# A change to a kernel

A Trainium2 kernel in Tile. Each change is traced through the code before it is run; then its result is given, and at the end why.

## The inputs

From the reference program:

~~~python
D_MODEL = 1024
BATCH = 1
SEQ = 512
DEPTH = 1
CHUNK = 64
Q_BLOCK = 128
MLA_HEADS = 8
MLA_NOPE = 64
MLA_ROPE = 32
MLA_QK = MLA_NOPE + MLA_ROPE
MLA_V = 64
Q_LORA = 256
KV_LORA = 128
ROPE_BASE = 10000.0
CA_HEADS = 8
CA_HEAD_DIM = 64
LEFT_CHUNKS = 8
BAND = (LEFT_CHUNKS + 1) * CHUNK
MAX_REL = 256
MLA_WIDTH = MLA_HEADS * MLA_V
CA_WIDTH = CA_HEADS * CA_HEAD_DIM
IN_WIDTHS = (Q_LORA, KV_LORA, MLA_ROPE, CA_WIDTH, CA_WIDTH, CA_WIDTH, D_MODEL, D_MODEL)
IN_WIDTH = Q_LORA + KV_LORA + MLA_ROPE + 3 * CA_WIDTH + 2 * D_MODEL
N_GROUPS = 4
EXPERTS_PER_GROUP = 8
N_EXPERTS = N_GROUPS * EXPERTS_PER_GROUP
TOP_K = 2
EXPERT_FF = 256
NORM_EPS = 1e-6
NEG_INF = -1e30
N_MOD = 6
DEPTH_2 = 2
N_HEADS = 8
HEAD_DIM = D_MODEL // N_HEADS
IDX_HEADS = 8
IDX_DIM = 64
IDX_TOPK_MAX = 256
N_KV_GROUPS = 2
HEADS_PER_GROUP = N_HEADS // N_KV_GROUPS
CMP_LEN = 32
CMP_STRIDE = 16
CMP_HID = 256
SLC_BLK = 64
N_SLC_MAX = 16
WIN = 512
D_FF = 4 * D_MODEL
REL_BUCKETS = 32
Q_BLK = 128
def setup_inputs(seed=0):
    out = dict(first_inputs(seed))
    for name, value in second_inputs(seed + 1).items():
        if name != "x":
            out[name + "_2"] = value
    return out
def setup_inputs(seed=0):
    import zlib
    import numpy as np
    out = dict(_drawn_inputs(seed))
    spreads = {}
    factors = {'g_mix': 2.709,
     'g_q': 6.94,
     'g_kv': 2.857,
     'b_re': 3.14,
     'g_attn_2': 3.684,
     'g_mlp_2': 5.001,
     'a_g_q_lat_2': 4.937,
     'a_g_kv_lat_2': 8.0,
     'a_g_k_idx_2': 5.03,
     'g_kv_shared_2': 41.803,
     'cmp_pos_k_2': 5.766,
     'g_final_2': 31.525,
     'cmp_pos_v_2': 8.0}
    for name, (base, spread) in spreads.items():
        noise = np.random.default_rng([zlib.crc32(name.encode()), seed]).standard_normal(out[name].shape)
        drawn = base * np.exp(spread * noise) if base else spread * noise
        out[name] = __import__('jax').numpy.asarray(drawn.astype(out[name].dtype))
    for name, factor in factors.items():
        out[name] = (out[name] * factor).astype(out[name].dtype)
    return out
~~~

## The kernel

This version passes the check below. Parts that the changes do not touch are left out, as marked.

~~~python
import contextlib
import math
import numpy as np
import concourse.bass as bass
import concourse.tile as tile
from concourse import mybir
F32 = mybir.dt.float32
F32R = mybir.dt.float32r
I32 = mybir.dt.int32
AF = mybir.ActivationFunctionType
OP = mybir.AluOpType
AX = mybir.AxisListType
T = 512
D = 1024
KD = 8
NEG = -1.0e30
EPS = 1e-6
Y_OVER = 2048
Y_LAST = 1792
Y_ROWS = 2176
# ... lines 21 to 24 left out
class Kern:
# ... lines 26 to 28 left out
        self.A = A
# ... lines 30 to 35 left out
    def mm(self, ps, l, r, start, stop):
        return self.nc.tensor.matmul(ps, lhsT=l, rhs=r, start=start, stop=stop)
# ... lines 38 to 41 left out
    def split(self, src, hi, lo, scale=None, pool=False):
        nc = self.nc
        if scale is None:
            nc.scalar.copy(hi, src)
        else:
            nc.scalar.activation(out=hi, in_=src, func=AF.Copy, scale=scale)
        if pool:
            return nc.gpsimd.tensor_tensor(out=lo, in0=src, in1=fv(hi), op=OP.subtract)
        if scale is None:
            return nc.vector.tensor_tensor(out=lo, in0=src, in1=fv(hi), op=OP.subtract)
        return nc.vector.scalar_tensor_tensor(out=lo, in0=src, scalar=scale, in1=fv(hi), op0=OP.mult, op1=OP.subtract)
# ... lines 53 to 59 left out
        self.split(raw, hi, lo, pool=pool)
# ... lines 61 to 63 left out
    def wraw(self, name, c):
        src = self.A[name][c]
# ... lines 66 to 68 left out
    def bank(self, tag, shape=(128, T)):
        pool = {"mm": self.pmm, "s": self.pss, "t": self.pst, "o": self.pso}[tag]
        return pool.tile(list(shape), F32, tag=tag, name=tag)
# ... lines 72 to 95 left out
        for _ in self.proj_gen(*a, **kw):
# ... lines 97 to 114 left out
        ps = self.bank("o", (128, 4 * len(sqs)))
# ... lines 116 to 119 left out
    def nat_rstd(self, ps, n, exp=False):
# ... lines 121 to 136 left out
    def square(self, acc, src, rows=128, scale=1.0, pool=False):
# ... lines 138 to 151 left out
        st = Ctx()
        st.gain, st.both, st.acc, st.acc2, st.xh, st.xl = gain, both, None, None, [], []
# ... lines 154 to 156 left out
        st, x = self.nx, self.xT[:, k]
# ... lines 158 to 161 left out
        st.acc = self.square(st.acc, x)
# ... lines 163 to 165 left out
        st = self.nx
        st.nat = self.nat_rstd(self.sums([st.acc]), D, exp)
# ... lines 168 to 192 left out
    def transp(self, i, p):
        nc = self.nc
        n = 128 * (i + 1)
        ps = self.pst.tile([128, T], F32, tag="t", name="t")
# ... lines 197 to 199 left out
        pt = self.ph.tile([128, T], F32, tag="pt", name="pt", bufs=4)
        self.copy(pt[:, :n], ps[:, :n])
        return pt
    def copy(self, out, in_):
        self.cpi += 1
        if self.cpi % 3 == 0 and not self.act_copies:
            self.nc.vector.tensor_copy(out, in_)
        else:
            self.nc.scalar.copy(out, in_)
# ... lines 209 to 229 left out
    def run(self):
        tc, nc, A = self.tc, self.nc, self.A
# ... lines 232 to 250 left out
    def pools(self, ctx):
# ... lines 252 to 255 left out
        self.small = pool("small", 4)
# ... lines 257 to 262 left out
        self.ydr = pool("dram", 1, space=bass.MemoryType.DRAM).tile([Y_ROWS, D], F32, name="ydr")
    def phase(self, name):
        return self.tc.tile_pool(name=name, bufs=1)
    def X(self, name, dt=F32):
        return self.ar.tile([128, T], dt, tag="x", name=name, bufs=40)
    def XS(self, name, n, dt=F32):
        return [self.X(f"{name}{i}", dt) for i in range(n)]
    def O(self, name, dt=F32):
# ... lines 271 to 273 left out
    def P(self, tag, bufs, dt=F32):
        return self.ph.tile([128, T], dt, tag=tag, name=tag, bufs=bufs)
    def setup(self):
        nc, A, c = self.nc, self.A, self.const
        self.ident = c.tile([128, 128], F32, name="ident")
# ... lines 279 to 290 left out
    def trig(self):
        nc, A = self.nc, self.A
# ... lines 293 to 312 left out
    def warm(self, n):
        ps = self.bank("o", (128, 128))
        for _ in range(n):
            last = self.mm(ps, self.ones, self.ones, True, True)
# ... lines 317 to 337 left out
    def start(self):
        nc, A = self.nc, self.A
# ... lines 340 to 352 left out
        with self.phase("start") as self.ph:
# ... lines 354 to 380 left out
            for k in range(KD):
# ... lines 382 to 388 left out
                ins = nc.gpsimd.tensor_scalar(hf, xs[k], A1[:, k:k + 1], mod[:, k:k + 1], op0=OP.mult, op1=OP.add)
# ... lines 390 to 398 left out
    def pair_steps(self, prep, evac, at=1, lag=1):
# ... lines 400 to 424 left out
    def block1_mixer(self):
        nc, A = self.nc, self.A
# ... lines 427 to 432 left out
        with self.phase("mla") as self.ph:
# ... lines 434 to 452 left out
            self.split(kt[64:96], krh[64:96], krl[64:96])
# ... lines 454 to 457 left out
            def values(c):
                hi, lo = self.wload("w_vb", c)
                for t in range(4):
                    s = slice(128 * t, 128 * t + 128)
                    for kk in range(2):
                        k = 2 * c + kk
                        self.mm3(pv[t], hh[k][:, s], hl[k][:, s], hi[:, kk], lo[:, kk], k == 0, k == KD - 1)
            values(0)
            ps = self.sums([sqk, sqq])
            nat = self.small.tile([128, 8], F32, tag="nat8", name="nat8")
            v = self.small.tile([128, 8], F32, tag="v8", name="v8")
# ... lines 469 to 474 left out
            self.split(self.wraw("w_ukv", 0), wk, wkl)
            wk, wkl = wk[:, 0], wkl[:, 0]
            nc.vector.scalar_tensor_tensor(out=lat, in0=lat, scalar=gkv, in1=rk, op0=OP.mult, op1=OP.mult)
            self.split(lat, lath[2], latl[2])
            values(2)
            scale = 96.0 ** -0.5
            mq = self.X("mq")
            nc.vector.tensor_scalar(mq[0:64], rq[0:64], scale, None, op0=OP.mult)
            nc.vector.scalar_tensor_tensor(out=mq[R], in0=tr[R], scalar=scale, in1=rq[R], op0=OP.mult, op1=OP.mult)
            values(3)
            for t in range(4):
                nc.scalar.copy(vb[t], pv[t])
            va = self.XS("va", 4)
            for t in range(4):
# ... lines 489 to 491 left out
                nc.scalar.copy(va[t], ps)
# ... lines 493 to 495 left out
            kbuf = [(self.X("kh", F32R), self.X("kl", F32R)) for _ in range(3)]
            kbuf.append((self.P("kh", 1, F32R), self.P("kl", 1, F32R)))
            for pair in kbuf:
                for dst, src in zip(pair, (krh, krl)):
                    nc.gpsimd.tensor_scalar(dst[64:96], fv(src[64:96]), 1.0, 1.0, op0=OP.mult, op1=OP.mult)
            wq, wql = [self.ph.tile([128, 2, 512], F32R, name=f"wq{j}") for j in range(2)]
            def prep(hp):
                if hp % 2 == 0:
                    self.split(self.wraw("w_uq", hp // 2), wq, wql)
# ... lines 505 to 508 left out
                for e in range(2):
                    h = 2 * hp + e
                    kh, kl = kbuf[h % 4]
                    self.split(pk[64 * e:64 * e + 64], kh[0:64], kl[0:64])
# ... lines 513 to 519 left out
                    qh, ql = self.O("qh", F32R), self.O("ql", F32R)
                    self.split(qf[0:96], qh[0:96], ql[0:96], pool=False)
# ... lines 522 to 525 left out
            def ev_in(b, ps):
                if b < 6:
                    ev_qk(b + 2, ps)
                else:
                    g = self.X("gate")
                    nc.scalar.activation(out=g, in_=ps, func=AF.Tanh, scale=0.5)
# ... lines 532 to 535 left out
            self.pair_steps(prep, lambda hp, o: nc.scalar.copy(oa[hp], o), 3)
            for _ in ada:
                pass
        ob = [self.O(f"ob{i}") for i in range(4)]
        oh, ol = [None] * 8, [None] * 8
        def split_o(i, o):
            oh[i], ol[i] = self.X("oh", F32R), self.X("ol", F32R)
            self.split(o, oh[i], ol[i])
        self.np = 6
        with self.phase("band") as self.ph:
            def prep(hp):
                qh, ql, kh, kl = [self.X("qkb", F32R) for _ in range(4)]
                self.split(qkb[:, hp], qh, ql)
                self.split(qkb[:, 4 + hp], kh, kl)
                qs, ks, vs, ms = [], [], [], []
                for e in range(2):
                    h = 2 * hp + e
                    m = self.P("ms", 4)
                    nc.sync.dma_start(m, A["rel_bias"][h])
# ... lines 555 to 563 left out
            self.pair_steps(prep, lambda hp, o: nc.scalar.copy(ob[hp], o))
            for g in self.fillers:
                for _ in g:
                    pass
        self.fillers = []
        with self.phase("mixout") as self.ph:
            self.preload("w_in", 14)
            for i, o in enumerate(oa + ob):
                split_o(i, o)
            xT = self.xT = self.R("xT")
            nc.sync.dma_start(xT, A["x"].rearrange("k p t -> p k t"))
            mh, ml = [], []
            gb = []
            def ev_gate(b, ps):
                g = self.P("gb", 2)
                nc.scalar.activation(out=g, in_=ps, func=AF.Tanh, scale=0.5)
                gb.append(g)
            for m in range(8):
# ... lines 582 to 594 left out
                mh.append(self.O("mh", F32R))
                ml.append(self.P("ml", 8, F32R))
                self.split(part[0], mh[m], ml[m], 0.5)
# ... lines 598 to 612 left out
            self.early = {}
            self.proj_tr("w_out", range(8), mh, ml, ev_out)
            logits(7)
    def first_onehot(self, is_, iota, shape, name):
        nc = self.nc
        n = shape[-1]
        v = self.ph.tile(shape, F32, tag="fo", name="fo", bufs=2)
        nc.vector.scalar_tensor_tensor(out=v, in0=is_, scalar=-64.0, in1=iota, op0=OP.mult, op1=OP.add)
        m = self.ph.tile(shape[:2], F32, tag="fm", name="fm", bufs=2)
        nc.vector.tensor_reduce(out=m, in_=v, axis=AX.X, op=OP.min)
        oh = self.ph.tile(shape, F32, tag=name, name=name, bufs=1)
        nc.vector.tensor_tensor(out=oh, in0=v, in1=m.unsqueeze(2).broadcast_to(shape), op=OP.is_equal)
        return oh
    def moe_prelude(self):
# ... lines 627 to 631 left out
        wr, ws = [self.X(n)[:, 0:288].rearrange("p (k e) -> p k e", e=36) for n in ("wrout", "wshift")]
        nc.sync.dma_start(wr, self.A["w_route"])
        br = self.vec("b_route")
        self.mul(ws, wr, mod[:, 24:32].unsqueeze(2).broadcast_to((128, KD, 36)))
        self.mul(wr, wr, a2.unsqueeze(2).broadcast_to((128, KD, 36)))
        pb = self.bank("o", (128, 36))
        for k in range(KD):
            self.mm(pb, self.ones, ws[:, k], k == 0, k == KD - 1)
# ... lines 640 to 645 left out
        for half in range(2):
            for k in range(4):
                j = 4 * half + k
                nc.gpsimd.tensor_scalar(self.dgA[half][:, 128 * k:128 * k + 128], self.ident, a2[:, j:j + 1], 1.0, op0=OP.mult, op1=OP.mult)
    def clear(self, a, b):
        for r in range(2 * a, 2 * b):
            for half in range(2):
                self.nc.sync.dma_start(self.ydr[128 * r:128 * r + 128, 512 * half:512 * half + 512], self.zero)
    def early_expert(self, e, part):
        nc = self.nc
        if part == 0:
            gu = []
            for k in range(KD):
                gu.append(self.X("we"))
                nc.sync.dma_start(gu[k], self.A["w_gu"][e, k // 2][:, k % 2])
            self.early[e] = [gu, None]
            return
        dn = [[self.O("we") for _ in range(2)] for _ in range(2)]
        for f in range(2):
            for half in range(2):
                nc.sync.dma_start(dn[f][half], self.A["w_dn"][e, f][:, 512 * half:512 * half + 512])
        self.early[e][1] = lambda f, half: dn[f][half]
    def tokens_natural(self):
        nc, tc = self.nc, self.tc
        out = self.h2n = [[[None, None] for _ in range(4)] for _ in range(2)]
        parts = [(half, t) for half in range(2) for t in range(4)]
        rn = self.nx.nat
        ps, full = [], []
        def products(n):
            half, t = parts[n]
            pt = self.bank(("mm", "mm", "s", "t", "s", "t", "s", "t")[n])
            for k in range(4):
                b = slice(128 * k, 128 * k + 128)
                self.last = self.mm(pt[:, b], self.xT[:, 4 * half + k, 128 * t:128 * t + 128], self.dgA[half][:, b], True, True)
            ps.append(pt)
        def upper(n):
            half, t = parts[n]
            out[0][t][half], out[1][t][half] = hi, _ = self.X("h2h", F32R), self.X("h2l", F32R)
            nc.scalar.activation(out=hi, in_=ps[n], func=AF.Copy, scale=rn[:, t:t + 1])
            if n in (2, 3):
                full.append(self.X("h2"))
                nc.scalar.activation(out=full[-1], in_=ps[n], func=AF.Copy, scale=rn[:, t:t + 1])
# ... lines 688 to 691 left out
        def early(n):
            with tc.issue_after(self.subs[n].ins):
                self.lower(ps[n], rn[:, n:n + 1], out[0][n][0], out[1][n][0])
        upper(0)
        early(0)
        for n in range(2, 6):
            products(n)
        with tc.issue_after(self.exps[0].ins):
# ... lines 700 to 703 left out
        with tc.issue_after(self.last.ins):
            self.warmed = self.warm(12)
        yield
        early(1)
        with tc.issue_after(self.exps[1].ins):
# ... lines 709 to 711 left out
        with tc.issue_after(self.behind.ins):
# ... lines 713 to 721 left out
    def route(self, rn, pl):
        nc, ph, st = self.nc, self.ph, self.rt
        io = self.vec("k_iota")
        tri = ph.tile([128, 128], F32, name="tri")
        nc.sync.dma_start(tri, self.A["k_tri"])
# ... lines 727 to 735 left out
        def soft(src, n, name):
            m = t4(name + "m")
            nc.vector.tensor_reduce(out=m, in_=src, axis=AX.X, op=OP.max)
            e = tl(name + "e", n)
            self.subs.append(nc.vector.tensor_tensor(out=e, in0=src, in1=bc(m, n), op=OP.subtract))
            self.exps.append(nc.scalar.activation(out=e, in_=e, func=AF.Exp))
            return e
        def total(e, name):
            z = t4(name)
            nc.vector.tensor_reduce(out=z, in_=e, axis=AX.X, op=OP.add)
            return z
        def best(e, n, name):
            mx = t4(name + "x")
            nc.vector.tensor_reduce(out=mx, in_=e, axis=AX.X, op=OP.max)
# ... lines 750 to 757 left out
        es = tl("es", 8)
        for t in range(4):
            nc.vector.tensor_tensor(out=prod[:, t], in0=el[:, t], in1=goh[:, t].unsqueeze(2).broadcast_to((128, 4, 8)), op=OP.mult)
            nc.vector.tensor_reduce(out=es[:, t], in_=prod[:, t].rearrange("p g e -> p e g"), axis=AX.X, op=OP.add)
        ee = soft(es, 8, "e")
# ... lines 763 to 768 left out
        for j, oh in enumerate((o1, o2)):
# ... lines 770 to 779 left out
        ps = self.bank("o", (128, 5, 32))
        with self.tc.issue_after(self.warmed.ins):
# ... lines 782 to 794 left out
        wts = ph.tile([128, 4, 2], F32, name="wts")
        nc.vector.tensor_tensor(out=wts[:, :, 0], in0=m1, in1=den, op=OP.mult)
        nc.vector.tensor_tensor(out=wts[:, :, 1], in0=m2, in1=den, op=OP.mult)
        cw = tl("cw", 32)
        tmp = tl("tmp32", 32)
        nc.vector.tensor_tensor(out=cw, in0=R[0], in1=bc(wts[:, :, 0], 32), op=OP.mult)
        nc.vector.tensor_tensor(out=tmp, in0=R[1], in1=bc(wts[:, :, 1], 32), op=OP.mult)
        nc.vector.tensor_tensor(out=cw, in0=cw, in1=tmp, op=OP.add)
        yield
        st.pos, st.cw = tl("pos1", 32), cw
# ... lines 805 to 816 left out
        for j, s in enumerate((1, 2, 4, 8, 16)):
# ... lines 818 to 825 left out
        nc.vector.tensor_reduce(out=ebs[:, 0:16], in_=eb, axis=AX.X, op=OP.add)
# ... lines 827 to 830 left out
        nc.vector.tensor_reduce(out=ebs[:, 16:17], in_=npair, axis=AX.X, op=OP.add)
        ids = ph.tile([1, 17], I32, name="ids")
        nc.vector.tensor_copy(ids, ebs)
        yield
        so = ph.tile([128, 32], F32, name="so")
        nc.vector.tensor_tensor(out=so, in0=cur, in1=nb, op=OP.subtract)
        nc.vector.tensor_scalar(so, so, 64.0, -64.0, op0=OP.mult, op1=OP.add)
        slot = tl("slot", 32)
        nc.vector.tensor_tensor(out=slot, in0=pos, in1=so.unsqueeze(1).broadcast_to((128, 4, 32)), op=OP.add)
# ... lines 840 to 842 left out
        oslot = ph.tile([128, 4, 2], F32, name="oslot")
        for j in range(2):
            nc.vector.tensor_tensor(out=tmp, in0=slot, in1=R[j], op=OP.mult)
            nc.vector.tensor_reduce(out=oslot[:, :, j], in_=tmp, axis=AX.X, op=OP.add)
        nc.vector.tensor_scalar(oslot, oslot, -1.0, None, op0=OP.add)
        st.oslot, st.wts, st.ids = oslot, wts, ids
        lane = ph.tile([128, 2], F32, name="lane")
        wr = ph.tile([128, 16, 3], F32, name="wrf")
        nc.vector.tensor_tensor(out=tmp.rearrange("p t n -> p (t n)"), in0=self.ident, in1=self.io, op=OP.mult)
        nc.vector.tensor_reduce(out=lane[:, 0:1], in_=tmp.rearrange("p t n -> p (t n)"), axis=AX.X, op=OP.add)
        nc.vector.tensor_scalar(lane[:, 1:2], lane[:, 0:1], 2.0, None, op0=OP.mult)
        nc.vector.tensor_scalar(wr[:, :, 0], self.io[:, 0:16], 256.0, lane[:, 1:2], op0=OP.mult, op1=OP.add)
        nc.vector.tensor_scalar(lane[64:128, 0:1], lane[64:128, 0:1], -64.0, None, op0=OP.add)
        for e in range(2):
            p = slice(64 * e, 64 * e + 64)
            nc.vector.tensor_scalar(wr[p, :, 1], cnt.rearrange("p (q e) -> p q e", e=2)[p, :, e], lane[p, 0:1], 8192.0, op0=OP.is_le, op1=OP.mult)
        nc.vector.tensor_tensor(out=wr[:, :, 0], in0=wr[:, :, 0], in1=wr[:, :, 1], op=OP.add)
        nc.vector.tensor_scalar(wr[:, :, 1], wr[:, :, 0], 1.0, None, op0=OP.add)
        st.wrow = ph.tile([128, 16, 2], I32, name="wrow")
        nc.vector.tensor_copy(st.wrow, wr[:, :, 0:2])
        row = tl("row", 32)
        nc.vector.scalar_tensor_tensor(out=row, in0=self.io[:, 0:32].unsqueeze(1).broadcast_to((128, 4, 32)), scalar=64.0, in1=pos, op0=OP.mult, op1=OP.add)
        yrow, over, hit = [ph.tile([128, 4, 2], F32, name=n) for n in ("yrow", "over", "hit")]
        for j in range(2):
            nc.vector.tensor_tensor(out=tmp, in0=row, in1=R[j], op=OP.mult)
            nc.vector.tensor_reduce(out=yrow[:, :, j], in_=tmp, axis=AX.X, op=OP.add)
        nc.vector.tensor_scalar(hit, oslot, 128.0, None, op0=OP.is_lt)
        nc.vector.scalar_tensor_tensor(out=over, in0=oslot, scalar=float(Y_OVER - Y_LAST), in1=hit, op0=OP.add, op1=OP.mult)
        nc.vector.tensor_scalar(over, over, float(Y_LAST), None, op0=OP.add)
        nc.vector.tensor_tensor(out=over, in0=over, in1=yrow, op=OP.subtract)
# ... lines 873 to 880 stand in the diff
        gu, dn = [], []
        for c in range(4):
            w = self.ph.tile([128, 2, 512], F32, tag="wm", name="wm", bufs=12)
            nc.sync.dma_start(w, self.A["w_gu"][s, c].rearrange("a p k n -> p (a k) n"))
            gu += [w[:, 0], w[:, 1]]
        for f in range(2):
            w = self.ph.tile([128, 2, 512], F32, tag="wm", name="wm", bufs=12)
            nc.sync.dma_start(w.rearrange("p h n -> p (h n)"), self.A["w_dn"][s, f].rearrange("a p n -> p (a n)"))
            dn.append(w)
        return gu, lambda f, half: dn[f][:, half]
    def up(self, st, q, load):
        nc, ph = self.nc, self.ph
        ws = [load(e) for e in st.es[q]]
        ps = self.bank("s")
        c0 = 128 * q
        for k in range(KD):
            for e in range(2):
                self.mm(ps[64 * e:64 * e + 64], st.xg[k][:, c0 + 64 * e:c0 + 64 * e + 64], ws[e][0][k], k == 0, k == KD - 1)
        hid = ph.tile([128, 256], F32, tag="hid", name="hid", bufs=2)
        nc.scalar.activation(out=hid, in_=ps[:, 0:256], func=AF.Silu)
        nc.vector.tensor_tensor(out=hid, in0=hid, in1=ps[:, 256:512], op=OP.mult)
        return ws, hid
    def down(self, st, q, ws, hid):
        nc, ph = self.nc, self.ph
        pt = self.bank("o", (128, 2, 128))
        for f in range(2):
            nc.tensor.transpose(pt[:, f], hid[:, 128 * f:128 * f + 128], self.ident)
        ht = ph.tile([128, 2, 128], F32, tag="ht", name="ht", bufs=2)
        nc.scalar.copy(ht, pt)
        yh, yl = [], []
        for half in range(2):
            py = self.bank("t")
            for f in range(2):
                for e in range(2):
                    self.mm(py[64 * e:64 * e + 64], ht[:, f, 64 * e:64 * e + 64], ws[e][1](f, half), f == 0, f == 1)
            if st.row is not None:
                y = self.X("y")
                nc.scalar.copy(y, py)
                r = st.row + 128 * q
                if st.row < Y_LAST:
                    nc.gpsimd.indirect_dma_start(out=self.ydr.rearrange("n (f d) -> (n f) d", f=2), in_=y, in_offset=None,
                                                 out_offset=bass.IndirectOffsetOnAxis(ap=self.rt.wrow[:, r // 128, half:half + 1], axis=0),
                                                 bounds_check=2 * Y_ROWS - 1, oob_is_err=False)
                else:
                    nc.scalar.dma_start(self.ydr[r:r + 128, 512 * half:512 * half + 512], y)
                continue
            h, l = [(self.O, self.X)[half](n, F32R) for n in ("yh", "yl")]
            self.split(py, h, l, st.ws[q])
            yh.append(h)
# ... lines 930 to 935 stand in the diff
            pss = [self.bank("mm", (128, 2, 256)) for _ in js]
            for e in range(2):
                for part in range(2):
                    for j, ps in zip(js, pss):
                        k = 2 * j + e
                        for t in range(4):
                            src = self.h2n[part][t][k // 4][:, 128 * (k % 4):128 * (k % 4) + 128]
                            self.mm(ps[:, e, :n], src, st.d[:, t, :n], t == 0 and part == 0, t == 3 and part == 1)
            for j, ps in zip(js, pss):
                g = self.X("xg").rearrange("p (e n) -> p e n", e=2)
                for e in range(2):
                    c = 24 + 2 * j + e
                    self.nc.scalar.activation(out=g[:, e, :n], in_=ps[:, e, :n], func=AF.Identity, bias=self.mod[:, c:c + 1])
                st.xg += [g[:, 0], g[:, 1]]
    def untranspose(self, st):
        nc = self.nc
        for q in range(len(st.es)):
            pt = self.bank("t")
            for t in range(4):
                nc.tensor.transpose(pt[:, 128 * t:128 * t + 128], st.dc[:, t, 128 * q:128 * q + 128], self.ident)
            dt = self.X("dt", F32R)
            nc.vector.tensor_scalar(dt, pt, 0.0, None, op0=OP.not_equal)
            w = self.small.tile([128, 1], F32, tag="cws", name="cws", bufs=4)
            junk = self.X("junk")
            nc.scalar.activation(out=junk, in_=pt, func=AF.Copy, accum_out=w)
            st.dts.append(dt)
            st.ws.append(w)
    def scatter(self, st, ks, done=None):
        nc = self.nc
        n = len(st.ys)
        for k in ks:
            ps = self.bank("mm")
            for i in range(n):
                for part in range(2):
                    self.mm(ps, st.ys[i][part][k // 4][:, 128 * (k % 4):128 * (k % 4) + 128], st.dts[i], i == 0 and part == 0, i == n - 1 and part == 1)
            nc.vector.scalar_tensor_tensor(out=self.xT[:, k], in0=ps, scalar=self.mod[:, 40 + k:41 + k], in1=self.xT[:, k], op0=OP.mult, op1=OP.add)
            if done:
                done(k)
    def unit(self, es, n, row):
        st = Ctx()
        st.es, st.n, st.row, st.xg, st.ys, st.dts, st.ws = es, n, row, [], [], [], []
        if n == 256:
            st.d = self.ph.tile([128, 4, n], F32R, tag="d", name="d", bufs=1)
            if row is None:
                st.dc = self.ph.tile([128, 4, n], F32, tag="dc", name="dc", bufs=1)
        else:
            st.d = self.O("d", F32R).rearrange("p (t n) -> p t n", t=4)
            if row is None:
                st.dc = self.O("dc").rearrange("p (t n) -> p t n", t=4)
        return st
    def base_unit(self, u, cuts=1):
        nc, r = self.nc, self.rt
        st = self.unit([[4 * u, 4 * u + 1], [4 * u + 2, 4 * u + 3]], 256, 256 * u if u < 7 else None)
        s4 = lambda ap: ap.rearrange("p t (e s) -> p t e s", e=4)
        f = (128, 4, 4, 64)
        fc = (128, 4 // cuts, 4, 64)
        io = self.io[:, 1:65].unsqueeze(1).unsqueeze(1).broadcast_to(fc)
        x = slice(4 * u, 4 * u + 4)
        for c in range(cuts):
            t = slice(4 // cuts * c, 4 // cuts * (c + 1))
            self.behind = nc.vector.tensor_tensor(out=s4(st.d)[:, t], in0=io, in1=r.pos[:, t, x].unsqueeze(3).broadcast_to(fc), op=OP.is_equal)
        if st.row is None:
            nc.vector.tensor_tensor(out=s4(st.dc), in0=s4(fv(st.d)), in1=r.cw[:, :, x].unsqueeze(3).broadcast_to(f), op=OP.mult)
        return st
    def over_unit(self, oslot, ids, row=None):
        nc, ph, wts = self.nc, self.ph, self.rt.wts
        es = [nc.values_load(ids[0:1, j:j + 1], engines=[mybir.EngineType.SP], min_val=0, max_val=31) for j in range(2)]
        st = self.unit([es], 128, row)
        for t in range(4):
            a = st.d[:, t, 0:128]
            if row is None:
                b = st.dc[:, t, 0:128]
                c = ph.tile([128, 128], F32, tag="oc", name="oc", bufs=2)
                for j, x in enumerate((b, c)):
                    nc.vector.tensor_scalar(x, self.io, oslot[:, t, j:j + 1], wts[:, t, j:j + 1], op0=OP.is_equal, op1=OP.mult)
                nc.vector.tensor_tensor(out=b, in0=b, in1=c, op=OP.add)
            c = ph.tile([128, 128], F32, tag="oc", name="oc", bufs=2)
# ... lines 1013 to 1039 stand in the diff
        nc.sync.dma_start(io, A["k_iota2"])
        r = self.rt = Ctx()
        self.norm_nat(exp=True)
        self.early_expert(2, 1)
        self.subs, self.exps = [], []
        nat = self.tokens_natural()
        next(nat)
        route = self.route(self.nx.nat, self.pl)
        next(route)
        next(nat)
        next(route)
        next(nat)
        while not hasattr(r, "pos"):
            next(route)
        st = self.base_unit(0, 4)
        next(nat)
        self.gather(st, range(4), True)
# ... lines 1057 to 1081 stand in the diff
        nc.vector.tensor_copy(os2, r.oslot)
        nc.vector.tensor_copy(ids2, r.ids[:, 0:16])
        with self.tc.For_i(0, n, 1):
            nc.vector.tensor_scalar(os2, os2, -128.0, None, op0=OP.add)
# ... lines 1086 to 1097 stand in the diff
        m = self.O("ms")
        self.nc.sync.dma_start(m, self.A["rel_bias_2"][h])
        self.nc.gpsimd.affine_select(out=m, in_=m, pattern=[[-1, T]], compare_op=OP.is_ge, fill=NEG, base=384, channel_multiplier=1)
        return m
    def pv(self, o, i, v, pt, start, stop):
        for j in range(i + 1):
            self.mm(o[:, 128 * i:128 * i + 128], v[j], pt[:, 128 * j:128 * j + 128], start and j == 0, stop and j == i)
    def norm_dsa(self):
        gf = self.vec("g_final")
        ga = self.vec("g_attn0")
        self.mul(ga, ga, gf)
        st = self.norm(ga, gf)
        self.gf = gf
        st.first = []
        for name, b in (("a_w_idx", 0), ("a_w_in", 0)):
            src = self.A[name][b]
            n = src.shape[2]
            raw = self.ph.tile(list(src.shape), F32, tag="wm", name="wm", bufs=12)
            self.nc.sync.dma_start(raw, src)
            w = []
            for half in range(2):
                w.append([self.X("wf", F32R)[:, 0:4 * n].rearrange("p (k n) -> p k n", k=4) for _ in range(2)])
                self.split(raw[:, 4 * half:4 * half + 4], *w[half], pool=True)
            st.first.append((self.bank("s"), n, w))
# ... lines 1122 to 1125 left out
    def dsa_first(self, k):
        st = self.nx
        for ps, n, w in st.first:
            hi, lo = w[k // 4]
            self.mm3(ps[:n], hi[:, k % 4], lo[:, k % 4], st.xh[k], st.xl[k], k == 0, k == KD - 1)
    def dsa(self):
        nc, A, xT, small = self.nc, self.A, self.xT, self.small
        st = self.nx
# ... lines 1134 to 1139 left out
        def s4(name, n=4):
            return small.tile([128, n], F32, tag=name, name=name, bufs=1)
        def ev_idx(b, ps):
            self.split(ps[0:64], kih[0:64], kil[0:64], gk[0:64])
            nc.scalar.copy(w8[0:8], ps[64:72])
            sq["k"] = self.square(None, ps[0:64], 64)
            nc.scalar.copy(kih[64:128], fv(kih[0:64]))
            nc.scalar.copy(kil[64:128], fv(kil[0:64]))
        def ev(b, ps):
            if b < 2:
                nc.scalar.activation(out=cq[b], in_=ps, func=AF.Copy, scale=gq[:, b:b + 1])
                self.split(cq[b], cqh[b], cql[b])
                sq["q"] = self.square(sq.get("q"), ps)
            else:
                nc.scalar.copy(kf, ps)
# ... lines 1155 to 1165 left out
        def factors(*parts):
            w = 4 * len(parts)
            v, f = s4("fv" + str(w), w), s4("f" + str(w), w)
            for j, (src, n) in enumerate(parts):
                nc.vector.scalar_tensor_tensor(out=v[:, 4 * j:4 * j + 4], in0=src, scalar=1.0 / n, in1=rr2, op0=OP.mult, op1=OP.mult)
# ... lines 1171 to 1175 left out
        self.dsa_first(KD - 1)
# ... lines 1177 to 1181 left out
        pt = self.bank("o", (128, 4, 8))
        for t in range(4):
            nc.tensor.transpose(pt[:, t], w8[0:8, 128 * t:128 * t + 128], self.ident[0:8, 0:8])
        nc.vector.tensor_copy(wi, pt)
# ... lines 1186 to 1188 left out
        for _ in range(3):
# ... lines 1190 to 1192 left out
        for b in range(4):
# ... lines 1194 to 1197 left out
            self.split(ps, qih[b], qil[b])
            if b == 1:
                for _ in proj:
                    pass
        ps = self.sums([sq["q"], sq["v"]])
# ... lines 1203 to 1208 left out
        def index_step(i, hp):
            n = 128 * (i + 1)
            q = slice(128 * i, 128 * i + 128)
            def a():
                ss = [self.bank("mm" if i == 1 else ("s", "t")[hp % 2]) for _ in range(2)]
                for x, k, first, last in ((qih, kih, True, False), (qih, kil, False, False), (qil, kih, False, True)):
                    for e in range(2):
                        r = slice(64 * e, 64 * e + 64)
                        self.mm(ss[e][:, :n], x[hp][r, q], k[r, :n], first, last)
# ... lines 1218 to 1236 left out
        def topk(i):
# ... lines 1238 to 1241 left out
            else:
                with self.tc.issue_after(last[i + 1].ins):
                    self.mul(sc[:, :n], sc[:, :n], rki[:, :n])
            for r in range(16):
                m8 = small.tile([128, 8], F32, tag="m8", name="m8")
# ... lines 1247 to 1251 left out
            last[i] = nc.vector.tensor_scalar(sb[:, :n], sc[:, :n], -2.0e38, NEG, op0=OP.is_gt, op1=OP.mult)
            yield
        def rounds(i, n=16):
            if i not in best:
                best[i] = topk(i)
            for _ in range(n):
                next(best[i], None)
        best, last = {}, {}
# ... lines 1260 to 1266 left out
        self.split(kf, kvh, kvl, pool=True)
        for b in range(2):
            nc.vector.scalar_tensor_tensor(out=cq[b], in0=cq[b], scalar=128.0 ** -0.5, in1=rq, op0=OP.mult, op1=OP.mult)
            cqh[b], cql[b] = self.X("cqh", F32R), self.X("cql", F32R)
            self.split(cq[b], cqh[b], cql[b])
# ... lines 1272 to 1274 left out
        def query_step(h):
            def a():
# ... lines 1277 to 1284 left out
                if h < 3:
                    self.split(pq, qh, ql)
                else:
                    f = self.P("qf", 2)
                    nc.scalar.copy(f, pq)
                    self.split(f, qh, ql, pool=True)
# ... lines 1291 to 1297 left out
            def c(pa):
                af = self.P("qf", 2)
                nc.scalar.copy(af, pa)
                qa[h] = self.X("qah", F32R), self.X("qal", F32R)
                self.split(af, *qa[h], pool=True)
            return a, b, c
        self.pipe([query_step(h) for h in range(8)], 1)
        pt = self.bank("t")
        for t in range(4):
            nc.tensor.transpose(pt[:, 128 * t:128 * t + 128], kf[:, 128 * t:128 * t + 128], self.ident)
        cn = self.X("cn")
        nc.scalar.copy(cn, pt)
# ... lines 1310 to 1313 left out
        def step(i, h, after):
# ... lines 1315 to 1326 left out
            def c(pt):
# ... lines 1328 to 1330 left out
                for j in range(i + 1):
                    self.mm(o, cnat[j], pt[:, 128 * j:128 * j + 128], j == 0, j == i)
                if h % 4 == 3:
                    x = ot[i, h // 4] = self.X("oth", F32R), self.X("otl", F32R)
                    f = self.P("qf", 2)
                    nc.scalar.copy(f, os[i])
                    self.split(f, *x, pool=True)
# ... lines 1338 to 1344 left out
        for h in range(8):
# ... lines 1346 to 1353 left out
            self.split(po, oh[h], ol[h])
        self.norm(self.vec("g_mlp0"))
        with self.tc.issue_after(last[1].ins):
            rb1 = self.bcast_rows(r1)
            for k in range(KD):
# ... lines 1359 to 1363 left out
    def mlp(self, l):
        nc, xT = self.nc, self.xT
        st = self.nx
# ... lines 1367 to 1369 left out
        else:
            xn = [[None] * 2 for _ in range(4)]
        def hook1():
            st.nat = self.nat_rstd(self.sums([st.acc]), D)
            if l == 1:
                st.rn2 = self.small.tile([128, 4], F32, tag="rn2", name="rn2")
                self.mul(st.rn2, st.nat, st.nat)
        def hook2():
# ... lines 1378 to 1382 left out
            for t in range(4):
                for half in range(2):
                    pt = self.bank("t")
                    for k in range(4):
                        nc.tensor.transpose(pt[:, 128 * k:128 * k + 128], xT[:, 4 * half + k, 128 * t:128 * t + 128], self.ident)
                    a = self.O("xn")
                    nc.scalar.copy(a, pt)
                    xn[t][half] = a
        if l == 1:
            gf = self.ph.tile([128, D], F32, name="gf")
            g = self.A["g_final_2"]
            nc.sync.dma_start(gf, bass.AP(tensor=g.tensor, offset=g.offset, ap=[[0, 128], [1, D]]))
            ss = self.small.tile([128, 8], F32, tag="ssf", name="ssf")
        def finish(t0, t1):
            n = t1 - t0
            s4 = self.small.tile([128, n], F32, tag="s4", name="s4")
            v = ss[:, 2 * t0:2 * t1].rearrange("p (t h) -> p t h", h=2)
            nc.vector.tensor_tensor(out=s4, in0=v[:, :, 0], in1=v[:, :, 1], op=OP.add)
            y = self.small.tile([128, n], F32, tag="y4", name="y4")
            self.col_rstd(s4, y, D)
            for t in range(t0, t1):
                a, b = xn[t]
                nc.scalar.activation(out=a, in_=a, func=AF.Copy, scale=y[:, t - t0:t - t0 + 1])
# ... lines 1406 to 1408 left out
        for q in range(4):
            hh, hl = [], []
            def ev_up(b, ps):
# ... lines 1412 to 1415 left out
                self.split(r, a, c)
                hh.append(a)
                hl.append(c)
            up = self.proj_gen(f"w_up{l}", range(8 * q, 8 * q + 8), xh, xl, ev_up)
            for n, _ in enumerate(up):
# ... lines 1421 to 1433 left out
            else:
                for half in range(2):
                    last = q == 3 and half == 1
                    ps = [self.bank(g) for g in "sstt"]
                    for cc in ((0,), (1,), (2, 3)) if last else ((0,), (1,), (2,), (3,)):
# ... lines 1439 to 1458 left out
    def shared_kv(self):
        nc, A, ph = self.nc, self.A, self.ph
        st = self.nx
        xh, xl = st.xh, st.xl
        raw, kh, kl = {}, {}, {}
        def ev(b, ps):
# ... lines 1465 to 1467 left out
            else:
# ... lines 1469 to 1471 left out
                self.split(f, kh[b], kl[b], pool=True)
        pos = ph.tile([128, 2, 32], F32, name="pos")
        nc.sync.dma_start(pos, A["cmp_pos"])
        self.proj_tr("w_kv", [0, 1, 2, 3], xh, xl, ev, banks=("mm", "s"), hooks=((0, self.norm_nat), (1, self.norm_rb)))
        ss = []
        for j in range(2):
            s = ph.tile([128, 32, 2, 32], F32, tag="st", name="st", bufs=2)
# ... lines 1479 to 1499 left out
        def values(j):
            w = [self.wload("w_kvv", 2 * j + c) for c in range(2)]
            for t in range(4):
                ps = self.bank("mm")
                s = slice(128 * t, 128 * t + 128)
                for k in range(KD):
                    hi, lo = w[k // 4]
                    self.mm3(ps[:, :256], xh[k][:, s], xl[k][:, s], hi[:, k % 4], lo[:, k % 4], k == 0, k == KD - 1)
                nc.scalar.activation(out=vs[t][:, 256 * j:256 * j + 256], in_=ps[:, :256], func=AF.Copy, scale=st.nat[:, t:t + 1])
        values(0)
        pt = self.bank("t", (128, 2, 128))
        for f in range(2):
            nc.tensor.transpose(pt[:, f], hc[:, 128 * f:128 * f + 128], self.ident)
        ht = ph.tile([128, 2, 128], F32, name="hct")
        nc.scalar.copy(ht, pt)
        w2 = [self.wraw("cmp_w2", j) for j in range(2)]
        values(1)
        kc = self.rbp.tile([128, 64], F32, tag="kc", name="kc", bufs=1)
        pk = self.bank("o", (128, 64))
        for f in range(2):
            self.mm(pk, w2[0][:, f], ht[:, f, 0:64], f == 0, f == 1)
# ... lines 1521 to 1533 left out
    def nsa(self, rb, kc, vc, kh, kl, vs):
        nc, A, xT, ph = self.nc, self.A, self.xT, self.ph
# ... lines 1536 to 1558 left out
        pt = self.bank("o", (128, 4, 24))
# ... lines 1560 to 1645 left out
    half = 16
# ... lines 1647 to 1742 left out
~~~

## The check

Each version is built for the chip and then run in the instruction-level simulator with its race detector on. The run must end, and the outputs must be finite and agree with the reference within bounds. A version can fail by a data race, a semaphore race, a deadlock, NaN or inf, wrong values, a read of memory that it has not written, or a refusal by the build. The simulator fills memory that was never written with NaN and refuses most reads of bytes that still belong to an earlier tile. Tile gives a tile its slot at its first write; tiles of one tag take their slots in the order in which the code first writes them, while other ready work may be reordered; a deadlock over slots is found when the kernel is built.

## Change 1, to the kernel above

~~~diff
--- before.py
+++ after.py
@@ -873,8 +873,9 @@
         nc.vector.tensor_scalar(hit, oslot, 0.0, None, op0=OP.is_ge)
         nc.vector.tensor_tensor(out=over, in0=over, in1=hit, op=OP.mult)
         nc.vector.tensor_tensor(out=yrow, in0=yrow, in1=over, op=OP.add)
-        st.yrow = ph.tile([128, 4, 2], I32, name="yrowi")
-        nc.vector.tensor_copy(st.yrow, yrow)
+        st.yrow = [ph.tile([128, 4, 2], I32, name=f"yrowi{h}") for h in range(2)]
+        for h in range(2):
+            nc.vector.tensor_scalar(st.yrow[h], yrow, 2.0, float(h), op0=OP.mult, op1=OP.add)
     def load_expert(self, e):
         nc = self.nc
         s = bass.ds(e, 1) if not isinstance(e, int) else slice(e, e + 1)
@@ -930,6 +931,41 @@
             yl.append(l)
         if yh:
             st.ys.append((yh, yl))
+    def narrow_pair(self, st):
+        nc, ph = self.nc, self.ph
+        def load(i, src):
+            w = ph.tile([128, 2, 512], F32, tag=("d", "dc")[i % 2], name="wn", bufs=1)
+            nc.sync.dma_start(w, src)
+            return w
+        ps = self.bank("s")
+        for e in range(2):
+            s = bass.ds(st.es[0][e], 1)
+            for c in range(4):
+                w = load(c, self.A["w_gu"][s, c].rearrange("a p k n -> p (a k) n"))
+                for k in range(2):
+                    self.mm(ps[64 * e:64 * e + 64], st.xg[2 * c + k][:, 64 * e:64 * e + 64], w[:, k], c == 0 and k == 0, c == 3 and k == 1)
+        hid = ph.tile([128, 256], F32, tag="hid", name="hid", bufs=2)
+        nc.scalar.activation(out=hid, in_=ps[:, 0:256], func=AF.Silu)
+        nc.vector.tensor_tensor(out=hid, in0=hid, in1=ps[:, 256:512], op=OP.mult)
+        pt = self.bank("o", (128, 2, 128))
+        for f in range(2):
+            nc.tensor.transpose(pt[:, f], hid[:, 128 * f:128 * f + 128], self.ident)
+        ht = ph.tile([128, 2, 128], F32, tag="ht", name="ht", bufs=2)
+        nc.scalar.copy(ht, pt)
+        py = [self.bank("t") for _ in range(2)]
+        for e in range(2):
+            s = bass.ds(st.es[0][e], 1)
+            for f in range(2):
+                w = load(f, self.A["w_dn"][s, f].rearrange("a p (h n) -> p (a h) n", h=2))
+                for half in range(2):
+                    self.mm(py[half][64 * e:64 * e + 64], ht[:, f, 64 * e:64 * e + 64], w[:, half], f == 0, f == 1)
+        yh, yl = [], []
+        for half in range(2):
+            h, l = [(self.O, self.X)[half](n, F32R) for n in ("yh", "yl")]
+            self.split(py[half], h, l, st.ws[0])
+            yh.append(h)
+            yl.append(l)
+        st.ys.append((yh, yl))
     def gather(self, st, parts, late=False):
         n = st.n
         for js in zip(parts[0::2], parts[1::2]) if late else ((j,) for j in parts):
@@ -1013,27 +1049,35 @@
             nc.vector.tensor_scalar(c, self.io, oslot[:, t, 0:1], None, op0=OP.is_equal)
             nc.vector.scalar_tensor_tensor(out=a, in0=self.io, scalar=oslot[:, t, 1:2], in1=c, op0=OP.is_equal, op1=OP.add)
         return st
-    def combine(self):
+    def combine(self, behind):
         nc, r = self.nc, self.rt
+        ydr = self.ydr.rearrange("n (f d) -> (n f) d", f=2)
+        mark = self.small.tile([128, 1], F32, tag="mark", name="mark", bufs=1)
+        last = nc.gpsimd.tensor_copy(mark, behind)
         zs = []
-        for t in range(4):
-            y = []
-            for j in range(2):
-                w = self.ph.tile([128, 2, 512], F32, tag="wm", name="yg", bufs=12).rearrange("p h n -> p (h n)")
-                nc.gpsimd.indirect_dma_start(out=w, out_offset=None, in_=self.ydr[:, :],
-                                             in_offset=bass.IndirectOffsetOnAxis(ap=r.yrow[:, t, j:j + 1], axis=0))
-                y.append(w)
-            nc.scalar.activation(out=y[0], in_=y[0], func=AF.Copy, scale=r.wts[:, t, 0:1])
-            nc.vector.scalar_tensor_tensor(out=y[1], in0=y[1], scalar=r.wts[:, t, 1:2], in1=y[0], op0=OP.mult, op1=OP.add)
-            zs.append(y[1])
+        for h in range(2):
+            z = []
+            for t in range(4):
+                y = []
+                for j in range(2):
+                    y.append(self.X("yg"))
+                    with self.tc.issue_after(last.ins):
+                        nc.gpsimd.indirect_dma_start(out=y[j], out_offset=None, in_=ydr,
+                                                     in_offset=bass.IndirectOffsetOnAxis(ap=r.yrow[h][:, t, j:j + 1], axis=0))
+                nc.scalar.activation(out=y[0], in_=y[0], func=AF.Copy, scale=r.wts[:, t, 0:1])
+                nc.vector.scalar_tensor_tensor(out=y[1], in0=y[1], scalar=r.wts[:, t, 1:2], in1=y[0], op0=OP.mult, op1=OP.add)
+                z.append(y[1])
+            zs.append(z)
         return zs
-    def add_combined(self, zs):
+    def add_combined(self, zs, done=None):
         nc = self.nc
         for k in range(KD):
             pt = self.bank("mm")
             for t in range(4):
-                nc.tensor.transpose(pt[:, 128 * t:128 * t + 128], zs[t][:, 128 * k:128 * k + 128], self.ident)
+                nc.tensor.transpose(pt[:, 128 * t:128 * t + 128], zs[k // 4][t][:, 128 * (k % 4):128 * (k % 4) + 128], self.ident)
             nc.vector.scalar_tensor_tensor(out=self.xT[:, k], in0=pt, scalar=self.mod[:, 40 + k:41 + k], in1=self.xT[:, k], op0=OP.mult, op1=OP.add)
+            if done:
+                done(k)
     def moe(self, done=None):
         nc, A, ph, xT = self.nc, self.A, self.ph, self.xT
         io = self.io = ph.tile([128, 128], F32, name="io128")
@@ -1057,25 +1101,21 @@
         for _ in route:
             pass
         units = [0, None] + list(range(1, 8))
-        for j, u in enumerate(units):
+        load = lambda e: self.early.pop(e) if isinstance(e, int) and e in self.early else self.load_expert(e)
+        for j, u in enumerate(units[1:] + [7]):
             m = len(st.es)
             if st.row is None:
                 self.untranspose(st)
-            nxt = None
-            if j + 1 < len(units):
-                u = units[j + 1]
-                nxt = self.over_unit(r.oslot, r.ids, Y_OVER) if u is None else self.base_unit(u)
+                break
+            nxt = self.over_unit(r.oslot, r.ids, Y_OVER) if u is None else self.base_unit(u)
             for q in range(m):
-                x = self.up(st, q, lambda e: self.early.pop(e) if isinstance(e, int) and e in self.early else self.load_expert(e))
-                if nxt is not None:
-                    self.gather(nxt, range(4 // m * q, 4 // m * (q + 1)))
+                x = self.up(st, q, load)
+                self.gather(nxt, range(4 // m * q, 4 // m * (q + 1)))
                 self.down(st, q, *x)
-                if nxt is None and q == 0:
-                    zs = self.combine()
-            prev, st = st, nxt
-            if done and j == len(units) - 2:
-                self.norm_dsa()
-        self.add_combined(zs)
+            st = nxt
+        self.down(st, 0, *self.up(st, 0, load))
+        ws = [self.load_expert(e) for e in st.es[1]]
+        behind = ws[1][0][0][:, 0:1]
         n = nc.values_load(r.ids[0:1, 16:17], min_val=0, max_val=7)
         os2 = ph.tile([128, 4, 2], F32, name="os2")
         ids2 = ph.tile([1, 16], I32, name="ids2")
@@ -1086,12 +1126,17 @@
             t = ph.tile([1, 16], I32, name="idst")
             nc.vector.tensor_copy(t[:, 0:14], ids2[:, 2:16])
             nc.vector.tensor_copy(ids2[:, 0:14], t[:, 0:14])
-            st = self.over_unit(os2, ids2)
-            self.gather(st, range(4))
-            self.untranspose(st)
-            self.down(st, 0, *self.up(st, 0, self.load_expert))
-            self.scatter(st, range(KD))
-        self.scatter(prev, range(KD), done)
+            so = self.over_unit(os2, ids2)
+            self.gather(so, range(4))
+            self.untranspose(so)
+            self.narrow_pair(so)
+            self.scatter(so, range(KD))
+        if done:
+            self.norm_dsa()
+        self.down(st, 1, *self.up(st, 1, lambda e: ws.pop(0)))
+        zs = self.combine(behind)
+        self.scatter(st, range(KD))
+        self.add_combined(zs, done)
     def mul(self, out, a, b):
         self.nc.vector.tensor_tensor(out=out, in0=a, in1=b, op=OP.mult)
     def bias_master(self, h):
~~~

### Trace

1. The hunks in order.
- `route`: `st.yrow` becomes two I32 tiles [128,4,2] holding `2*yrow + h`.
- `narrow_pair`: new. It loads weights into F32 [128,2,512] tiles of tags "d" and "dc" (bufs=1). It uses banks "s", "o", two "t", tags "hid", "ht", and O/X tiles.
- `combine(behind)`: a GpSimd copy `mark` reads `behind`. The 16 gathers go into tag "x" tiles from `ydr` viewed as [4352, 512].
- `add_combined`: index `zs[k // 4][t]`, and it now calls `done(k)`.
- `moe` loop: it runs over `units[1:] + [7]` with a break. Pair 0 of unit 7 and the loads for pair 1 come before `For_i`.
- After `For_i`: `norm_dsa`, pair 1, `combine`, `scatter`, `add_combined`.

2. Do the gather indices stay in range and match the writes? For units 0-6 `down` writes `ydr` as "(n f) d" with `wrow = 256*q + 2*lane + half` on the lanes within the expert's count, which is half `half` of row `128*q + lane`. The gather uses `2*yrow + h`, the same layout. The largest row is 2175, so the largest index is 4351 of 4352 rows. The values are integers below 2^24 and exact in fp32. Old code already wrote I32 from F32, by `tensor_copy`; here `tensor_scalar` writes a 4-byte dtype into SBUF. Each `yg` is [128,512] F32, one half row per partition.

3. The unit loop by hand. The list is [None,1,2,...,7,7].
- j=0: st is unit 0 (row 0, m=2), nxt is the overflow unit.
- j=1: st is the overflow unit (row 2048, m=1), nxt is unit 1, and `gather` covers range(0,4).
- j=4: st is unit 3, nxt is unit 4.
- j=7: st is unit 6, nxt is unit 7.
- j=8: st is unit 7 with row None, so `untranspose(st)` runs and the loop breaks.

All units are visited as before. `early` holds low-numbered experts in the printed lines, and unit 7 uses 28 to 31. `ws.pop(0)` gives expert 30, then 31, the order of `st.es[1]`. `behind` is taken before the pops, so it is column 0 of expert 31's first weight tile.

4. Are slots "d" and "dc" free inside `For_i`? Unit 7 allocates `st.d` and `st.dc` as [128,4,256], 4096 bytes each. `st.d` is last read by `gather(nxt, ...)` at j=7, and `st.dc` by `untranspose` at j=8, both before the loop. `over_unit` has n=128 and takes `self.O`, not these tags. The new tiles are 2×512×4 = 4096 bytes, so neither tag grows. `load(c)` alternates d, dc, d, dc. Each later load waits for the two matmuls on the previous tile of its tag, and those matmuls depend on nothing later. Tag "d" now holds F32R and F32 tiles. Whether the builder cares about mixed dtypes in a tag is something the Trainium skill does not say.

5. PSUM groups in `narrow_pair`. Group e=0 writes partitions 0-63 of `ps` with start at c=0,k=0 and ends before e=1 begins on 64-127. The Trainium skill, "PSUM — Partial Sum Buffer", says the start flag clears bits only for the quadrants written, so the halves are independent. `py[0]` and `py[1]` are separate live tiles of 512 fp32, one bank each, with start at f=0 and stop at f=1. Do two "t" banks exist? `ps = [self.bank(g) for g in "sstt"]` holds two at once. The `pt` of `untranspose(so)` is released by its two readers without needing `py`. All matmuls use K=128, so there are no different row tiles.

6. Tag "wm" across the loop. `load_expert` takes 6 tiles, so experts 30 and 31 hold all 12 slots from before `For_i` until `up` and `down` of pair 1 after it. Their loads wait for pair 0's tiles, which `self.down(st, 0, ...)` frees before the loop. The body no longer calls `load_expert`, so it needs no "wm" slot and cannot block on one.

7. The first "wm" write after the loop. `norm_dsa` now stands ahead of pair 1 and takes `raw` tiles of tag "wm" twice. Both wait for slots. `ws[0]` gu tile c=0 frees after the k=0,1 matmuls of `up(st, 1)`. What do those need? They need `ps = self.bank("s")`, `st.xg` and the weights.

`norm_dsa` calls `self.bank("s")` twice, but a slot is given at first write. Those writes are in `dsa_first`, reached through `done(k)` in `add_combined`, after `up`. So `up` gets "s" first, its matmuls run, and the raw loads proceed. The `wf` X tiles are written by `split(raw...)` before `yl`, `yg` in tag order. That chain runs up → raw → wf → later X writes. `up` writes no X tile, so the cycle does not close. `mark` reads `behind` and holds one gu tile only until that small copy runs.

8. Tag "x" (40 slots).
- Across the loop: unit 7's `xg` (4), `dts` (2) and pair 0's half-1 hi/lo (2) make 8. The old code held `dts` 2, `ys` 4 and the 8 `wf`.
- `h2n` (16) is live in both versions. Inside the body the printed load is lower than before.
- After the loop `h2n` is dead. Live are `wf` 8, `dts` 2, `ys` 4 and at most 16 `yg`, 30 in total. `xg` frees after `up`.
- `zs` keeps only 8, and each `y[0]` frees after its combine.
- `scatter` needs no X tile. `done(k)` builds `xh`/`xl` in lines 154-161, which are left out. The h=0 tiles free after k=3.

The printed count fits within 40.

9. Ordering of `ydr`. All writes of `down` (units 0-6 and overflow) are traced before `For_i`, and the gathers are traced after it. Tile orders them through the DRAM tile's history. Pair 1 of unit 7 goes through `scatter`, not `ydr`. Rows from `Y_LAST` on rely on `clear`, which is unchanged. `issue_after(last.ins)` adds only order edges on GpSimd, and `mark` depends on a load traced before the loop.

10. Final sums. `scatter(st)` has n=2 with `ys` in pair order 0, 1, matching `dts`. `add_combined` with k=0 reads `zs[0][t][:, 0:128]`, k=5 reads `zs[1][t][:, 128:256]`, and k=7 reads `zs[1][t][:, 384:512]`. `done(k)` follows the last update of `xT[:, k]`, and `norm_dsa` set `self.nx` before it. The body uses only `self.io`, `mod` and `h2n`. The `w_dn` rearrange gives [128,2,512] with `half` on dim 1, as in `down`.

11. Weighing. No printed line gives a certain fault. The riskiest new access is the `raw` load in `norm_dsa` waiting on a full "wm" tag. It is closed by `ps = self.bank("s")` in `up` being written before `dsa_first`, so the matmuls that free the slots can run. The remaining risks are a slot deadlock from left-out allocations of "x" or the O pool, and the mixed dtype on tag "d". The version is expected to pass.

Verdict before the run: it passes the check (chance of passing: 62 in 100).

### Result

The version passed the check.

## Why change 1 passed

A near version deadlocked:

~~~text
DeadlockException: Deadlock detected!
Tile wm_6430 (needed by I-6274, BassTileLoopBlock from kernel.py::1091) is waiting for a slot of tag 'wm' (without tag= or offset=, a tile's tag is its name) of pool 'moe' (bufs=12); all of that tag's slots are held by wm_6232, wm_6234, wm_6236, wm_6238, wm_6240, wm_6242, wm_6244, wm_6246, wm_6248, wm_6250, wm_6252, wm_6254.
If the tiles on a line above must be live at the same time, raise bufs= for their tag or give some of them another tag.
  line 1749, in kernel: with tile.TileContext(nc) as tc:
~~~

From that version to this one (the hunks that bear on the fault; one other is left out):

~~~diff
--- before.py
+++ after.py
@@ -932,4 +932,39 @@
         if yh:
             st.ys.append((yh, yl))
+    def narrow_pair(self, st):
+        nc, ph = self.nc, self.ph
+        def load(i, src):
+            w = ph.tile([128, 2, 512], F32, tag=("d", "dc")[i % 2], name="wn", bufs=1)
+            nc.sync.dma_start(w, src)
+            return w
+        ps = self.bank("s")
+        for e in range(2):
+            s = bass.ds(st.es[0][e], 1)
+            for c in range(4):
+                w = load(c, self.A["w_gu"][s, c].rearrange("a p k n -> p (a k) n"))
+                for k in range(2):
+                    self.mm(ps[64 * e:64 * e + 64], st.xg[2 * c + k][:, 64 * e:64 * e + 64], w[:, k], c == 0 and k == 0, c == 3 and k == 1)
+        hid = ph.tile([128, 256], F32, tag="hid", name="hid", bufs=2)
+        nc.scalar.activation(out=hid, in_=ps[:, 0:256], func=AF.Silu)
+        nc.vector.tensor_tensor(out=hid, in0=hid, in1=ps[:, 256:512], op=OP.mult)
+        pt = self.bank("o", (128, 2, 128))
+        for f in range(2):
+            nc.tensor.transpose(pt[:, f], hid[:, 128 * f:128 * f + 128], self.ident)
+        ht = ph.tile([128, 2, 128], F32, tag="ht", name="ht", bufs=2)
+        nc.scalar.copy(ht, pt)
+        py = [self.bank("t") for _ in range(2)]
+        for e in range(2):
+            s = bass.ds(st.es[0][e], 1)
+            for f in range(2):
+                w = load(f, self.A["w_dn"][s, f].rearrange("a p (h n) -> p (a h) n", h=2))
+                for half in range(2):
+                    self.mm(py[half][64 * e:64 * e + 64], ht[:, f, 64 * e:64 * e + 64], w[:, half], f == 0, f == 1)
+        yh, yl = [], []
+        for half in range(2):
+            h, l = [(self.O, self.X)[half](n, F32R) for n in ("yh", "yl")]
+            self.split(py[half], h, l, st.ws[0])
+            yh.append(h)
+            yl.append(l)
+        st.ys.append((yh, yl))
     def gather(self, st, parts, late=False):
         n = st.n
@@ -1097,6 +1130,8 @@
             self.gather(so, range(4))
             self.untranspose(so)
-            self.down(so, 0, *self.up(so, 0, self.load_expert))
+            self.narrow_pair(so)
             self.scatter(so, range(KD))
+        if done:
+            self.norm_dsa()
         self.down(st, 1, *self.up(st, 1, lambda e: ws.pop(0)))
         zs = self.combine(behind)
~~~

The tightest place is tag "wm", which has `bufs=12`. `load_expert` takes 4 + 2 = 6 tiles, so `ws = [self.load_expert(e) for e in st.es[1]]` holds 2 × 6 = 12 slots. Their readers are in `self.down(st, 1, *self.up(st, 1, lambda e: ws.pop(0)))` and, for one tile, also in `self.combine(behind)`, both of which the code places after `For_i`.

In the near version the loop body ran `self.down(so, 0, *self.up(so, 0, self.load_expert))`, which needs a thirteenth "wm" tile. The message states the rule: `wm_6430`, needed by the loop block `I-6274`, waits for a slot while twelve tiles hold all of them. The message gives only tile numbers, but the count matches the 12 tiles of `ws`, the only "wm" tiles in the printed code that are written before the loop and read after it. They free only after the loop, and the loop cannot start without a slot. The build found the cycle and gave no program.

`self.narrow_pair(so)` removes that need. Its `load` uses `tag=("d", "dc")[i % 2]` with `bufs=1`. Unit 7's `st.d` and `st.dc` are last read in `gather` and `untranspose` respectively, before the loop. Each new tile is 2 × 512 × 4 = 4096 bytes per partition, the same as [128,4,256], and it frees after its two matmuls.

The `raw` tiles of `norm_dsa` also use "wm". They now come after the loop and take slots that `up` frees, since the "s" banks of `norm_dsa` are first written later, in `dsa_first`.

On a chip. No chip run of this version is shown, and a pass in the simulator leaves that open.

The trace in hindsight. Step 6 decided it: 12 slots held across `For_i` and a body that no longer calls `load_expert`. Steps 4 and 7 closed the new tags and the `raw` wait.

Step 4 holds: unit 7's `st.d` is read by `base_unit` and last by `gather(nxt, ...)` at j=7. Step 10 is false in "The body uses only `self.io`, `mod` and `h2n`": the body also reads `os2`, `ids2`, `wts`, `self.ident` and the expert weights, and `scatter` updates `self.xT`. Step 9 overstates "Rows from `Y_LAST` on rely on `clear`": rows 2048 to 2175 are written by the overflow unit in `down`, and the calls of `clear` are not printed. Neither error bears on the result.

Step 3 rested on left-out lines for the keys of `early`. Step 8 rested on left-out lines for `done(k)` and did not count the O pool. The result settles the open doubts on mixed dtypes in tag "d" and on slot counts of "x" and O, for the build and the simulator only.

To carry over. When a change prefetches tiles before a `For_i` and reads them only after it, count them against `bufs` of their tag. Then check that the loop body allocates no tile of that tag beyond the slots left free.
